# A change to a kernel

A Trainium2 kernel in raw Bass. Each change is traced through the code before it is run; then its result is given, and at the end why.

## The inputs

From the reference program:

~~~python
D_MODEL = 2048
BATCH = 1
SEQ = 512
DEPTH = 1
CHUNK = 64
Q_BLOCK = 128
ROPE_THETA = 10000.0
EPS = 1e-6
MIX_WIDTH = D_MODEL
HEAD_DIM = 128
A_WIDTH = MIX_WIDTH // 2
B_WIDTH = MIX_WIDTH - A_WIDTH
A_HEADS = A_WIDTH // HEAD_DIM
B_HEADS = B_WIDTH // HEAD_DIM
IDX_HEADS = 16
IDX_DIM = 64
TOPK_MAX = 256
SPLITS = (A_WIDTH, A_WIDTH, A_WIDTH, A_WIDTH, IDX_HEADS * IDX_DIM, IDX_DIM, IDX_HEADS,
          B_WIDTH, B_WIDTH, B_WIDTH, B_WIDTH)
N_IN = sum(SPLITS)
DEPTH_2 = 2
SB_HEADS = 8
SB_HEAD_DIM = 128
SB_WIDTH = SB_HEADS * SB_HEAD_DIM
POOL_WINDOWS = (2, 4, 8, 16)
POOL_GROUPS = len(POOL_WINDOWS)
POOL_WIDTH = D_MODEL - SB_WIDTH
POOL_GROUP_DIM = POOL_WIDTH // POOL_GROUPS
MIX_WIDTH_2 = SB_WIDTH + POOL_WIDTH
EVEN_IN = 4 * SB_WIDTH + 2 * POOL_WIDTH
BLOCK_Q = 128
RWKV_HEAD_DIM = 64
RWKV_HEADS = D_MODEL // RWKV_HEAD_DIM
DECAY_LORA = 96
ICLR_LORA = 96
GN_EPS = 64e-5
L2_EPS = 1e-12
LN_EPS = 1e-5
DEEPNORM_ALPHA = (2 * DEPTH_2) ** 0.25
def setup_inputs(seed=0):
    out = dict(first_inputs(seed))
    for name, value in second_inputs(seed + 1).items():
        if name != "x":
            out[name + "_2"] = value
    return out
def setup_inputs(seed=0):
    import zlib
    import numpy as np
    out = dict(_drawn_inputs(seed))
    spreads = {}
    factors = {'ada_b': 4.129,
     'norm_g': 8.0,
     'q_norm_g': 8.0,
     'k_norm_g': 8.0,
     'idx_k_norm_g': 8.0,
     'hgrn_lb_logits': 8.0,
     'hgrn_norm_g': 8.0,
     'ev_pool_scale_2': 4.14,
     'od_w1_2': 8.0,
     'od_w2_2': 8.0,
     'od_a0_2': 8.0,
     'od_k_k_2': 36.091,
     'od_k_a_2': 6.318,
     'od_gn_w_2': 6.85,
     'od_gn_b_2': 25.707}
    for name, (base, spread) in spreads.items():
        noise = np.random.default_rng([zlib.crc32(name.encode()), seed]).standard_normal(out[name].shape)
        drawn = base * np.exp(spread * noise) if base else spread * noise
        out[name] = jnp.asarray(drawn.astype(out[name].dtype))
    for name, factor in factors.items():
        out[name] = (out[name] * factor).astype(out[name].dtype)
    return out
~~~

## The kernel

This version passes the check below. Parts that the changes do not touch are left out, as marked.

~~~python
import math
from contextlib import ExitStack
import numpy as np
import concourse.bass as bass
from concourse import mybir
F32 = mybir.dt.float32
F32R = mybir.dt.float32r
I32 = mybir.dt.int32
ACT = mybir.ActivationFunctionType
ALU = mybir.AluOpType
AX = mybir.AxisListType
P = 128
SEQ = 512
D = 2048
KT = D // P
TB = SEQ // P
LORA = 96
KW_W = 256
SLOTS = 4
SKT = KT // SLOTS
GC = 512
HEADS = 8
HD = 128
IDX_HEADS, IDX_DIM, N_SEL = 16, 64, 128
CH = 64
NCH = SEQ // CH
PAIRS = KT
ADA_GROUPS = 3 * D // GC
RMS_EPS, LN_EPS, GN_EPS, L2_EPS = 1e-6, 1e-5, 64e-5, 1e-12
ALPHA = 4.0 ** 0.25
ATT_SCALE = HD ** -0.5
IDX_SCALE = IDX_DIM ** -0.5
WI_SCALE = IDX_HEADS ** -0.5
NEG = -1e30
INADMISSIBLE = -3.0e38
TAKEN = -3.3e38
G_KW = 0
G_QI = 1
G_ATT = G_QI + 2
G_HG = G_ATT + HEADS
G_OUT1 = G_HG + HEADS
G_EVA = G_OUT1 + 4
G_POOL = G_EVA + HEADS
G_OUT2 = G_POOL + 4
G_LORA = G_OUT2 + 4
G_RW = G_LORA + 1
G_OUT3 = G_RW + 16
GROUPS = G_OUT3 + 4
COLS = {}
_at = 0
for _name, _n in (("c", 16), ("ada_b", 48), ("norm_g", 16), ("qg", 1), ("kg", 1), ("ikg", 1), ("lb0", 8),
                  ("lb1", 8), ("hg", 1), ("pscale", 8), ("mu", 96), ("w0", 16), ("a0", 16), ("k_k", 16),
                  ("k_a", 16), ("r_k", 16), ("gn_w", 16), ("gn_b", 16), ("ln_g", 32), ("ln_b", 32), ("freq", 2)):
    COLS[_name] = _at
    _at += _n
NCOLS = _at
MATS = ("ident", "mean128", "mean64", "swap128", "swap64", "neg_suffix", "neg_ones", "later_only", "later_neg",
        "mean2048", "ones64", "strict64", "incl_each", "lev1", "lev1t", "lev2t", "lev3t", "lev4t", "lev5t", "lev6t")
NMATS = len(MATS)
PI_IN = float(np.nextafter(np.float32(math.pi), np.float32(0)))
def _two_pi_parts():
    a = math.floor(2 * math.pi * 64) / 64
    b = math.floor((2 * math.pi - a) * 2 ** 17) / 2 ** 17
    return a, b, 2 * math.pi - a - b
TWO_PI = _two_pi_parts()
BAND_W = P + 16
ROW_W = [P * (b + 1) for b in range(TB)]
ROW_O = [sum(ROW_W[:b]) for b in range(TB)]
COL_W = [SEQ - P * b for b in range(TB)]
COL_O = [sum(COL_W[:b]) for b in range(TB)]
CAUSAL = sum(ROW_W)
def wait(eng, sem, value):
    if not isinstance(value, int) or value > 0:
        eng.wait_ge(sem, value)
def tile(buf, i):
    return buf[:, bass.ds(i * SEQ, SEQ)]
def build(nc, xT, positions, cols_d, mats_d, causal_i_d, rows_d, band_d, wpool_d, lora_d, lora1_d, kw_d, ada_d, w_d, out):
    ctx = ExitStack()
    with ctx:
        def sb(name, shape, dt=F32):
            return ctx.enter_context(nc.sbuf_tensor(name, shape, dt))
        def sem(name):
            return ctx.enter_context(nc.semaphore(name))
        x1_d = nc.dram_tensor("x1_scratch", (KT, P, SEQ), F32).ap()
        rkvg_d = nc.dram_tensor("rkvg_scratch", (4, KT, P, SEQ), F32).ap()
        at = (nc.sbuf_base + 31) // 32 * 32
        WS = sb("WS", [P, (2 * KT + 4 * SKT) * SEQ])
        WS_AT = at
        def placed(name, shape, offset):
            return nc.alloc_sbuf_tensor_at(name, shape, F32R, offset=WS_AT + 4 * offset)
        XH = placed("XH", [P, KT * SEQ], 0)
        XL = placed("XL", [P, KT * SEQ], KT * SEQ)
        WH = [placed(f"WH{r}", [P, SKT, GC], (2 * KT + SKT * r) * SEQ) for r in range(2)]
        WL = [placed(f"WL{r}", [P, SKT, GC], (2 * KT + SKT * (2 + r)) * SEQ) for r in range(2)]
        X = sb("X", [P, KT * SEQ])
        RAW = [sb(f"RAW{r}", [P, SKT * GC]) for r in range(2)]
        NWK = 18
        WK = sb("WK", [P, NWK * SEQ])
        TBL = sb("TBL", [P, CAUSAL + 4 * SEQ])
        COL = sb("COL", [P, NCOLS])
        MOD = sb("MOD", [P, 48])
        LB = sb("LB", [P, 8])
        OMLB = sb("OMLB", [P, 8])
        MAT = sb("MAT", [P, NMATS * P])
        SMALL = sb("SMALL", [P, 128])
        CI = sb("CI", [P, 3 * P], I32)
        SC = sb("SC", [P, 8])
        OMU = sb("OMU", [P, 6 * KT])
        PJ = ctx.enter_context(nc.psum_tensor("PJ", [P, 4, SEQ], F32))
        AB = ctx.enter_context(nc.psum_tensor("AB", [P, 4, SEQ], F32))
        def mat(name):
            i = MATS.index(name)
            return MAT[:, i * P:(i + 1) * P]
        def col(name, i=0):
            return COL[:, bass.ds(COLS[name] + i, 1)]
        def wk(i, n=1):
            return WK[:, i * SEQ:(i + n) * SEQ]
        MASK = TBL[:, 0:CAUSAL]
        COS = TBL[:, CAUSAL:CAUSAL + SEQ]
        SIN = TBL[:, CAUSAL + SEQ:CAUSAL + 2 * SEQ]
        COSI = TBL[:, CAUSAL + 2 * SEQ:CAUSAL + 3 * SEQ]
        SINI = TBL[:, CAUSAL + 3 * SEQ:CAUSAL + 4 * SEQ]
        RESET = COSI
        BAND = TBL[:, 0:8 * BAND_W]
        WP = TBL[:, 8 * BAND_W:8 * BAND_W + SEQ]
# ... lines 126 to 129 left out
        ada_used = sem("ada_used")
        ada_added = sem("ada_added")
        ones_set = sem("ones_set")
        row_sum = sem("row_sum")
        row_out = sem("row_out")
        row_used = sem("row_used")
        silu_c = sem("silu_c")
        angles = sem("angles")
        x_sq = sem("x_sq")
        x_sq_used = sem("x_sq_used")
        x_sd = sem("x_sd")
        raw_in = [sem(f"raw_in{r}") for r in range(2)]
        wh_ready = sem("wh_ready")
        wl_ready = sem("wl_ready")
        slot_done = sem("slot_done")
        evac_a = sem("evac_a")
        evac_d = sem("evac_d")
        src_ready = sem("src_ready")
        xh_ready = sem("xh_ready")
        xl_ready = sem("xl_ready")
        table_in = sem("table_in")
        band_in = sem("band_in")
        S = {}
        def s(name):
            if name not in S:
                S[name] = sem(name)
            return S[name]
        for name in ("sq", "stat", "sd", "qn", "swapped", "roped", "scores", "masked", "expd", "probs", "pt_t",
                     "pt_a", "pt_d", "pv", "gs"):
            s("at_" + name)
        block = ctx.enter_context(nc.Block())
        ada_sum = lambda b: WS[:, b * SEQ:(b + 1) * SEQ]
        ada_row = lambda b: WS[0:1, (2 + b) * SEQ:(3 + b) * SEQ]
        SILU = SMALL[:, 32:48]
        ADA_PE = SKT - 1
        def ada_pe(pe, cg, b, squares=False):
            wait(pe, row_out, cg - 1)
            for k in range(SLOTS):
                pe.wait_ge(ada_in[k], 16 * cg + 16)
                for j in range(ADA_PE):
                    at = (k * SKT + j) * SEQ
                    m = nc.tensor.matmul(AB[0:1, 2 + b, :], SILU[:, SKT * k + j:SKT * k + j + 1], WK[:, at:at + SEQ],
                                         start=k == 0 and j == 0, stop=False)
                m.then_inc(ada_used, 1)
                if squares:
                    kt = SKT * (cg - 1) + k
                    pe.wait_ge(x_sq, kt + 1)
                    nc.tensor.matmul(AB[:, 0, :], mat("mean2048"), wk(16 + kt % 2), start=kt == 0,
                                     stop=kt == KT - 1).then_inc(x_sq_used, 1)
                if k == 0 and not (isinstance(cg, int) and cg == 0):
                    ada_columns(pe, cg - 1, 1 - b)
            pe.wait_ge(ada_added, SLOTS * cg + SLOTS)
            nc.tensor.matmul(AB[0:1, 2 + b, :], SC[:, 3:4], ada_sum(b), start=False, stop=True).then_inc(row_sum, 1)
        def ada_columns(pe, cg, b):
            pe.wait_ge(row_out, cg + 1)
            for n in range(4):
                m = nc.tensor.matmul(AB[:, 1, bass.ds(4 * cg + n, 1)], ada_row(b)[:, n * P:(n + 1) * P],
                                     mat("ident")[0:1, 0:1], start=True, stop=True)
            m.then_inc(row_used, 1)
        def ada_act(act, cg, b):
            act.wait_ge(row_sum, cg + 1)
            wait(act, row_used, cg - 1)
            nc.scalar.activation(ada_row(b), AB[0:1, 2 + b, :], ACT.Copy).then_inc(row_out, 1)
        def ada_dve(dve, cg, b):
            wait(dve, row_sum, cg - 1)
            for k in range(SLOTS):
                if k:
                    dve.drain()
                dve.wait_ge(ada_in[k], 16 * cg + 16)
                w, c = WK[:, (SKT * k + ADA_PE) * SEQ:SKT * (k + 1) * SEQ], SILU[:, SKT * k + ADA_PE:SKT * (k + 1)]
                if k == 0:
                    nc.vector.tensor_scalar(ada_sum(b), w, c, None, ALU.mult).then_inc(ada_added, 1)
                else:
                    nc.vector.scalar_tensor_tensor(ada_sum(b), w, c, ada_sum(b), ALU.mult,
                                                   ALU.add).then_inc(ada_added, 1)
        def narrow(buf, w):
            return buf[:, 0:SKT * w].rearrange("p (j n) -> p j n", j=SKT)
        def pe_slot(pe, G, k, refill=None, tiles=4, bank=None, width=P):
            bank = PJ if bank is None else bank
# ... lines 209 to 223 left out
        def pe_group(pe, G, steps=None, refill=None, tiles=4, bank=None, ago=0, width=P):
            wait(pe, evac_a, G - ago)
            wait(pe, evac_d, G - ago)
            for k in range(SLOTS):
                pe_slot(pe, G, k, refill, tiles, bank, width)
                if steps is not None:
                    steps(k)
            if steps is not None:
                steps(4)
        def act_split(act, G, k, w=GC):
            g = SLOTS * G + k
            wait(act, raw_in[k % 2], 16 * (2 * G + k // 2 + 1))
            wait(act, slot_done, g - 1)
            nc.scalar.activation(WH[k % 2][:, :, 0:w], narrow(RAW[k % 2], w), ACT.Copy).then_inc(wh_ready, 1)
        def dve_split(dve, G, k, w=GC):
            g = SLOTS * G + k
            wait(dve, wh_ready, g + 1)
            nc.vector.tensor_tensor(WL[k % 2][:, :, 0:w], narrow(RAW[k % 2], w),
                                    WH[k % 2][:, :, 0:w].bitcast(F32), ALU.subtract).then_inc(wl_ready, 1)
        s("lora_scaled")
        def dve_lora_split(dve, G, k):
            raw = narrow(RAW[k % 2], 4 * LORA)
            wait(dve, raw_in[k % 2], 16 * (2 * G + k // 2 + 1))
            for m in range(2):
                at = COLS["mu"] + KT * m + SKT * k
                nc.vector.tensor_tensor(raw[:, :, (2 + m) * LORA:(3 + m) * LORA], raw[:, :, m * LORA:(m + 1) * LORA],
                                        COL[:, at:at + SKT].unsqueeze(2).to_broadcast([P, SKT, LORA]), ALU.mult)
            dve.drain()
            nc.vector.tensor_tensor(raw[:, :, 0:2 * LORA], raw[:, :, 0:2 * LORA], raw[:, :, 2 * LORA:4 * LORA],
                                    ALU.subtract).then_inc(s("lora_scaled"), 1)
            dve_split(dve, G, k, 4 * LORA)
        def act_kw_split(act, G, k):
            act_split(act, G, k, KW_W)
        def dve_kw_split(dve, G, k):
            dve_split(dve, G, k, KW_W)
        def act_lora_split(act, G, k):
            act.wait_ge(s("lora_scaled"), k + 1)
            act_split(act, G, k, 4 * LORA)
# ... lines 262 to 295 left out
        def act_refill(act, e, src, G, tiles=range(KT)):
            for kt in tiles:
                wait(act, src_ready, KT * e + kt + 1)
                if kt % SKT == 0:
                    wait(act, slot_done, SLOTS * (G - 1) + kt // SKT + 1)
                nc.scalar.activation(tile(XH, kt), src(kt), ACT.Copy).then_inc(xh_ready, 1)
        def dve_refill(dve, e, src, tiles=range(KT)):
            for kt in tiles:
                wait(dve, xh_ready, KT * e + kt + 1)
                nc.vector.tensor_tensor(tile(XL, kt), src(kt), tile(XH, kt).bitcast(F32),
                                        ALU.subtract).then_inc(xl_ready, 1)
        def evac_act_plain(n0, n1, scale0=1.0):
            def f():
                if scale0 != 1.0:
                    nc.scalar.activation(wk(0), PJ[:, 0, :], ACT.Copy, scale=scale0)
                    nc.scalar.activation(wk(1), PJ[:, 1, :], ACT.Copy).then_inc(evac_a, 1)
                else:
                    nc.scalar.activation(WK[:, n0 * SEQ:n1 * SEQ].rearrange("p (b n) -> p b n", n=SEQ),
                                         PJ[:, n0:n1, :], ACT.Copy).then_inc(evac_a, 1)
            return f
        def evac_dve_plain(n0, n1):
            def f():
                nc.vector.tensor_copy(WK[:, n0 * SEQ:n1 * SEQ].rearrange("p (b n) -> p b n", n=SEQ),
                                      PJ[:, n0:n1, :]).then_inc(evac_d, 1)
            return f
        def transpose_blocks(dst, src):
            for t in range(TB):
                m = nc.tensor.transpose(dst[:, t * P:(t + 1) * P], src[:, t * P:(t + 1) * P], mat("ident"))
            return m
        def att_pe(pe, h, k):
            if k == 0:
                wait(pe, s("at_sq"), h + 1)
                wait(pe, s("mix_done"), h)
                for j in range(2):
                    nc.tensor.matmul(AB[:, j, :], mat("mean128"), wk(4 + j), start=True, stop=True)
                transpose_blocks(AB[:, 2, :], wk(2)).then_inc(s("at_stat"), 1)
            elif k == 1:
                wait(pe, s("at_qn"), h + 1)
                for j in range(2):
                    m = nc.tensor.matmul(AB[:, j, :], mat("swap128"), wk(j), start=True, stop=True)
                m.then_inc(s("at_swapped"), 1)
            elif k == 2:
                wait(pe, s("at_roped"), h + 1)
                for b in range(TB):
                    m = nc.tensor.matmul(AB[:, b, 0:ROW_W[b]], wk(4)[:, b * P:(b + 1) * P], wk(5)[:, 0:ROW_W[b]],
                                         start=True, stop=True)
                m.then_inc(s("at_scores"), 1)
            elif k == 3:
                wait(pe, s("at_probs"), h + 1)
                for b in range(TB):
                    for kb in range(b + 1):
                        m = nc.tensor.transpose(AB[:, kb, b * P:(b + 1) * P],
                                                WK[:, 10 * SEQ + ROW_O[b] + kb * P:10 * SEQ + ROW_O[b] + (kb + 1) * P],
                                                mat("ident"))
                m.then_inc(s("at_pt_t"), 1)
            else:
                wait(pe, s("at_pt_a"), h + 1)
                wait(pe, s("at_pt_d"), h + 1)
                for kb in range(TB):
                    m = nc.tensor.matmul(AB[:, 0, kb * P:SEQ], wk(9)[:, kb * P:(kb + 1) * P],
                                         wk(13 + kb)[:, kb * P:SEQ], start=kb == 0, stop=kb == TB - 1)
                m.then_inc(s("at_pv"), 1)
        def att_act(act, h, k):
            if k == 0:
                wait(act, s("at_stat"), h + 1)
                nc.scalar.activation(wk(6, 2).rearrange("p (b n) -> p b n", n=SEQ), AB[:, 0:2, :], ACT.Sqrt,
                                     bias=SC[:, 0:1]).then_inc(s("at_sd"), 1)
            elif k == 2:
                wait(act, s("at_masked"), h + 1)
                for b in range(TB):
                    a = WK[:, 10 * SEQ + ROW_O[b]:10 * SEQ + ROW_O[b] + ROW_W[b]]
                    m = nc.scalar.activation(a, a, ACT.Exp, bias=SMALL[:, b:b + 1], scale=ATT_SCALE,
                                             accum_out=SMALL[:, 4 + b:5 + b])
                m.then_inc(s("at_expd"), 1)
            elif k == 3:
                wait(act, s("at_pt_t"), h + 1)
                nc.scalar.activation(wk(13), AB[:, 0, :], ACT.Copy)
                nc.scalar.activation(wk(14)[:, P:SEQ], AB[:, 1, P:SEQ], ACT.Copy).then_inc(s("at_pt_a"), 1)
        def att_act_pre(act, h, G):
            nc.scalar.drain()
            nc.scalar.activation(wk(4, 2), wk(0, 2), ACT.Square).then_inc(s("at_sq"), 1)
            wait(act, evac_d, G + 1)
            wait(act, s("mix_done"), h)
            nc.scalar.activation(wk(8), wk(3), ACT.Silu).then_inc(s("at_gs"), 1)
        def att_dve(dve, h, k):
            if k == 0:
                wait(dve, s("at_stat"), h + 1)
                nc.vector.tensor_copy(wk(9), AB[:, 2, :])
                wait(dve, s("at_sd"), h + 1)
                nc.vector.reciprocal(wk(6, 2), wk(6, 2))
                dve.drain()
                nc.vector.scalar_tensor_tensor(wk(0), wk(0), col("qg"), wk(6), ALU.mult, ALU.mult)
                nc.vector.scalar_tensor_tensor(wk(1), wk(1), col("kg"), wk(7), ALU.mult,
                                               ALU.mult).then_inc(s("at_qn"), 1)
            elif k == 1:
                wait(dve, s("at_swapped"), h + 1)
                for j in range(2):
                    nc.vector.tensor_tensor(wk(6 + j), AB[:, j, :], SIN, ALU.mult)
                    nc.vector.tensor_tensor(wk(j), wk(j), COS, ALU.mult)
                dve.drain()
                nc.vector.tensor_tensor(wk(4, 2), wk(0, 2), wk(6, 2), ALU.add).then_inc(s("at_roped"), 1)
            elif k == 2:
                wait(dve, s("at_scores"), h + 1)
                for b in range(TB):
                    nc.vector.tensor_tensor(WK[:, 10 * SEQ + ROW_O[b]:10 * SEQ + ROW_O[b] + ROW_W[b]],
                                            AB[:, b, 0:ROW_W[b]], MASK[:, ROW_O[b]:ROW_O[b] + ROW_W[b]], ALU.add)
                dve.drain()
                for b in range(TB):
                    nc.vector.reduce_max(SMALL[:, 8 + b:9 + b],
                                         WK[:, 10 * SEQ + ROW_O[b]:10 * SEQ + ROW_O[b] + ROW_W[b]], AX.X)
                dve.drain()
                nc.vector.tensor_scalar(SMALL[:, 0:4], SMALL[:, 8:12], -ATT_SCALE, None,
                                        ALU.mult).then_inc(s("at_masked"), 1)
                wait(dve, s("at_expd"), h + 1)
                nc.vector.reciprocal(SMALL[:, 12:16], SMALL[:, 4:8])
                dve.drain()
                for b in range(TB):
                    a = WK[:, 10 * SEQ + ROW_O[b]:10 * SEQ + ROW_O[b] + ROW_W[b]]
                    m = nc.vector.tensor_scalar(a, a, SMALL[:, 12 + b:13 + b], None, ALU.mult)
                m.then_inc(s("at_probs"), 1)
            elif k == 3:
                wait(dve, s("at_pt_t"), h + 1)
                nc.vector.tensor_copy(wk(15)[:, 2 * P:SEQ], AB[:, 2, 2 * P:SEQ])
                nc.vector.tensor_copy(wk(16)[:, 3 * P:SEQ], AB[:, 3, 3 * P:SEQ]).then_inc(s("at_pt_d"), 1)
            else:
                wait(dve, s("at_pv"), h + 1)
                wait(dve, s("at_gs"), h + 1)
                nc.vector.tensor_tensor(tile(X, h), AB[:, 0, :], wk(8), ALU.mult).then_inc(s("mix_done"), 1)
        ix = lambda n: s("ix_" + n)
        for name in ("sq", "stat", "sd", "qn", "swapped", "roped", "key", "logits", "relu", "acc"):
            ix(name)
        def kw_pe(pe, k):
            if k == 0:
                wait(pe, ix("sq"), 1)
                nc.tensor.matmul(AB[:, 0, :], mat("mean64"), wk(4), start=True, stop=True)
                transpose_blocks(AB[:, 1, :], wk(1)).then_inc(ix("stat"), 1)
            elif k == 1:
                wait(pe, ix("qn"), 1)
                nc.tensor.matmul(AB[:, 0, :], mat("swap64"), wk(0), start=True,
                                 stop=True).then_inc(ix("swapped"), 1)
        def kw_act(act, k):
            if k == 0:
                wait(act, ix("stat"), 1)
                nc.scalar.activation(wk(6), AB[:, 0, :], ACT.Sqrt, bias=SC[:, 0:1]).then_inc(ix("sd"), 1)
        def kw_act_pre(act):
            nc.scalar.drain()
            nc.scalar.activation(wk(4), wk(0), ACT.Square).then_inc(ix("sq"), 1)
        def kw_dve(dve, k):
            if k == 0:
                wait(dve, ix("stat"), 1)
                nc.vector.tensor_scalar(wk(17), AB[:, 1, :], WI_SCALE, None, ALU.mult)
                wait(dve, ix("sd"), 1)
                nc.vector.reciprocal(wk(6), wk(6))
                dve.drain()
                nc.vector.scalar_tensor_tensor(wk(0), wk(0), col("ikg"), wk(6), ALU.mult,
                                               ALU.mult).then_inc(ix("qn"), 1)
            elif k == 1:
                wait(dve, ix("swapped"), 1)
                nc.vector.tensor_tensor(wk(6), AB[:, 0, :], SINI, ALU.mult)
                nc.vector.tensor_tensor(wk(8), wk(0), COSI, ALU.mult)
                dve.drain()
                nc.vector.tensor_tensor(wk(9), wk(8), wk(6), ALU.add).then_inc(ix("key"), 1)
        def qi_pe(pe, u, k):
            if k == 0:
# ... lines 460 to 463 left out
                for j in range(4):
                    m = nc.tensor.matmul(AB[:, j, :], mat("swap64"), wk(j), start=True, stop=True)
                m.then_inc(ix("swapped"), 1)
            elif k == 1:
                wait(pe, ix("roped"), u + 1)
                n = 0
                for hh in range(8):
# ... lines 471 to 479 left out
        def qi_act(act, u, k):
            if k == 1:
                for n in range(32):
                    b = n % 4
                    wait(act, ix("logits"), 32 * u + n + 1)
                    wait(act, ix("acc"), 32 * u + n - 1)
                    nc.scalar.activation(wk(13 + n % 2)[:, 0:ROW_W[b]], AB[:, n % 4, 0:ROW_W[b]], ACT.Relu,
                                         scale=IDX_SCALE).then_inc(ix("relu"), 1)
        def qi_dve(dve, u, k):
            if k == 0:
                wait(dve, ix("swapped"), u + 2)
                for j in range(4):
                    nc.vector.tensor_tensor(wk(4 + (j % 4)), AB[:, j, :], SINI, ALU.mult)
                    nc.vector.tensor_tensor(wk(j), wk(j), COSI, ALU.mult)
                dve.drain()
                nc.vector.tensor_tensor(wk(0, 4), wk(0, 4), wk(4, 4), ALU.add).then_inc(ix("roped"), 1)
            elif k == 1:
                for n in range(32):
# ... lines 498 to 515 left out
        def select_rounds(dve, n):
            for r in range(n):
                for b in range(1, TB):
                    a = WK[:, 10 * SEQ + ROW_O[b]:10 * SEQ + ROW_O[b] + ROW_W[b]]
                    nc.vector.max(SMALL[:, 16 + 8 * b:24 + 8 * b], a)
                dve.drain()
                for b in range(1, TB):
                    a = WK[:, 10 * SEQ + ROW_O[b]:10 * SEQ + ROW_O[b] + ROW_W[b]]
                    nc.vector.match_replace(a, SMALL[:, 16 + 8 * b:24 + 8 * b], a, TAKEN)
                dve.drain()
# ... lines 526 to 541 left out
        for name in ("sig", "forget", "logf", "sums", "exps", "scaled", "tok", "v", "kl", "prod", "state", "o",
                     "sq", "ms", "sd"):
            hg(name)
        chunked = lambda a: a.rearrange("p (c n) -> p c n", n=CH)
        halves = lambda a, w: a.rearrange("p (c n) -> p c n", n=w)
        def hg_act_pre(act, h, G):
            nc.scalar.drain()
            wait(act, evac_d, G + 1)
            wait(act, s("mix_done"), HEADS + h)
            nc.scalar.activation(wk(4), wk(0), ACT.Silu)
            nc.scalar.activation(wk(5), wk(3), ACT.Silu)
            nc.scalar.activation(wk(6), wk(1), ACT.Sigmoid).then_inc(hg("sig"), 1)
            wait(act, hg("forget"), h + 1)
            nc.scalar.activation(wk(7), wk(6), ACT.Ln).then_inc(hg("logf"), 1)
        def hg_act_decays(act, h):
            wait(act, hg("sums"), h + 1)
            nc.scalar.activation(wk(12), wk(11), ACT.Exp, scale=-1.0)
            nc.scalar.activation(wk(11), wk(11), ACT.Exp)
            nc.scalar.activation(wk(9), wk(9), ACT.Exp)
            nc.scalar.activation(wk(14), wk(14), ACT.Exp)
            nc.scalar.activation(wk(10), wk(10), ACT.Exp)
            nc.scalar.activation(wk(13), wk(8), ACT.Exp)
            nc.scalar.activation(SMALL[:, 16:24], wk(8)[:, CH - 1:SEQ:CH], ACT.Exp).then_inc(hg("exps"), 1)
        def hg_dve_pre(dve, h):
            wait(dve, hg("sig"), h + 1)
            nc.vector.tensor_scalar(wk(6), wk(6), OMLB[:, bass.ds(h, 1)], LB[:, bass.ds(h, 1)], ALU.mult,
                                    ALU.add).then_inc(hg("forget"), 1)
            dve.drain()
            nc.vector.tensor_scalar(wk(1), wk(6), -1.0, 1.0, ALU.mult, ALU.add)
        def hg_dve_decays(dve, h):
# ... lines 572 to 576 left out
            for w, t in ((CH, 9), (CH // 2, 14)):
                b4, t4 = halves(wk(8), w), halves(wk(t), w)
                mid = b4[:, :, w // 2 - 1:w // 2].to_broadcast([P, SEQ // w, w // 2])
                nc.vector.tensor_tensor(t4[:, :, 0:w // 2], mid, b4[:, :, 0:w // 2], ALU.subtract)
                nc.vector.tensor_tensor(t4[:, :, w // 2:w], b4[:, :, w // 2:w], mid, ALU.subtract)
            b4 = halves(wk(8), CH // 4)
            nc.vector.tensor_tensor(halves(wk(11), CH // 4), b4,
                                    b4[:, :, CH // 8 - 1:CH // 8].to_broadcast([P, 4 * NCH, CH // 4]), ALU.subtract)
            nc.vector.tensor_tensor(chunked(wk(10)), b3[:, :, CH - 1:CH].to_broadcast([P, NCH, CH]), b3,
                                    ALU.subtract).then_inc(hg("sums"), 1)
            wait(dve, hg("exps"), h + 1)
# ... lines 588 to 595 left out
        blocks = lambda a: a.rearrange("p (t n) -> p t n", n=P)
        level_mask = lambda l: CI[:, l * P:(l + 1) * P].unsqueeze(1).to_broadcast([P, TB, P])
        VP = lambda t: WK[:, 15 * SEQ + 2 * P * t:15 * SEQ + 2 * P * (t + 1)]
        ST = lambda c: WK[:, 6 * SEQ + c * P:6 * SEQ + (c + 1) * P]
        def hg_pe(pe, h, k):
            if k == 1:
# ... lines 602 to 605 left out
                for bank, z in ((2, 9), (3, 14)):
                    for t in range(TB):
                        ts = slice(t * P, (t + 1) * P)
                        m = nc.tensor.matmul(AB[:, bank, ts], wk(z)[:, ts], wk(z)[:, ts], start=True, stop=True)
                m.then_inc(hg("tok"), 1)
            elif k == 2:
                wait(pe, hg("v"), h + 1)
                wait(pe, hg("kl"), h + 1)
                for t in range(TB):
                    ts = slice(t * P, (t + 1) * P)
                    nc.tensor.matmul(AB[:, 2, ts], wk(12)[:, ts], wk(11)[:, ts], start=True, stop=True)
                for t in range(TB):
# ... lines 618 to 620 left out
            elif k == 3:
                wait(pe, hg("state"), h + 1)
                for t in range(TB):
                    ts = slice(t * P, (t + 1) * P)
                    nc.tensor.matmul(AB[:, 3, ts], wk(17)[:, ts], wk(9)[:, ts], start=True, stop=True)
                    for c in (2 * t, 2 * t + 1):
                        if c:
                            cs = slice(c * CH, (c + 1) * CH)
                            m = nc.tensor.matmul(AB[:, 3, cs], ST(c), wk(13)[:, cs], start=False,
                                                 stop=True, skip_group_check=True)
                m.then_inc(hg("o"), 1)
            elif k == 4:
                wait(pe, hg("sq"), h + 1)
                nc.tensor.matmul(AB[:, 0, :], mat("mean128"), wk(11), start=True, stop=True).then_inc(hg("ms"), 1)
        def hg_act(act, h, k):
            if k == 0:
# ... lines 637 to 640 left out
            elif k == 3:
                wait(act, hg("o"), h + 1)
                nc.scalar.activation(wk(10), AB[:, 3, :], ACT.Copy)
                nc.scalar.activation(wk(11), AB[:, 3, :], ACT.Square).then_inc(hg("sq"), 1)
            elif k == 4:
                wait(act, hg("ms"), h + 1)
                nc.scalar.activation(wk(12), AB[:, 0, :], ACT.Sqrt, bias=SC[:, 0:1]).then_inc(hg("sd"), 1)
        def hg_dve(dve, h, k):
            if k == 0:
                hg_dve_decays(dve, h)
            elif k == 1:
# ... lines 652 to 660 left out
                for half in range(2):
                    rows = slice(half * CH, (half + 1) * CH)
                    m = nc.vector.tensor_copy(
                        WK[rows, 15 * SEQ:17 * SEQ].rearrange("p (t c n) -> p t c n", c=2, n=P)[:, :, half, :],
# ... lines 665 to 677 left out
            elif k == 4:
                wait(dve, hg("sd"), h + 1)
                nc.vector.reciprocal(wk(12), wk(12))
                dve.drain()
                nc.vector.scalar_tensor_tensor(wk(10), wk(10), col("hg"), wk(12), ALU.mult, ALU.mult)
                dve.drain()
                nc.vector.tensor_tensor(tile(X, HEADS + h), wk(10), wk(5), ALU.mult).then_inc(s("mix_done"), 1)
        SUM, RSTD = TBL[:, 0:SEQ], TBL[:, SEQ:2 * SEQ]
        SQR = [TBL[:, (2 + i) * SEQ:(3 + i) * SEQ] for i in range(2)]
        for name in ("in", "added", "stored"):
            s("res_" + name)
        def out_act(act, g, n, gate, bank):
            def f():
                wait(act, s("res_added"), g)
                for j in (2, 3):
                    scale = MOD[:, bass.ds(32 + n + j, 1)] if gate else 1.0
                    m = nc.scalar.activation(wk(14 + j), bank[:, j, :], ACT.Copy, scale=scale)
                m.then_inc(evac_a, 1)
            return f
        def out_dve(dve, g, n, kind, bank, G):
            def f():
# ... lines 699 to 717 left out
                else:
                    dve.drain().then_inc(s("res_added"), 1)
                    for j in range(4):
                        nc.vector.tensor_tensor(SUM, SUM, tile(X, n + j), ALU.add)
                        dve.drain()
            return f
        for name in ("sum", "mean", "xc", "sq", "used", "sd", "scaled", "out"):
            s("ln_" + name)
        def ln_pe(pe, l):
            wait(pe, s("ln_sum"), l + 1)
            nc.tensor.matmul(AB[:, 0, :], mat("mean2048"), SUM, start=True, stop=True).then_inc(s("ln_mean"), 1)
            for kt in range(KT):
                wait(pe, s("ln_sq"), KT * l + kt + 1)
                nc.tensor.matmul(AB[:, 1, :], mat("mean2048"), SQR[kt % 2], start=kt == 0,
                                 stop=kt == KT - 1).then_inc(s("ln_used"), 1)
        def ln_act(act, l):
            for kt in range(KT):
                wait(act, s("ln_xc"), KT * l + kt + 1)
                wait(act, s("ln_used"), KT * l + kt - 1)
                nc.scalar.activation(SQR[kt % 2], tile(X, kt), ACT.Square).then_inc(s("ln_sq"), 1)
            wait(act, s("ln_used"), KT * (l + 1))
            nc.scalar.activation(RSTD, AB[:, 1, :], ACT.Sqrt, bias=SC[:, 1:2]).then_inc(s("ln_sd"), 1)
            for kt in range(KT):
                wait(act, s("ln_scaled"), KT * l + kt + 1)
                nc.scalar.activation(tile(X, kt), tile(X, kt), ACT.Identity, scale=col("ln_g", KT * l + kt),
                                     bias=col("ln_b", KT * l + kt)).then_inc(s("ln_out"), 1)
        def ln_dve(dve, l):
            dve.drain().then_inc(s("ln_sum"), 1)
            wait(dve, s("ln_mean"), l + 1)
            for kt in range(KT):
                nc.vector.tensor_tensor(tile(X, kt), tile(X, kt), AB[:, 0, :],
                                        ALU.subtract).then_inc(s("ln_xc"), 1)
            wait(dve, s("ln_sd"), l + 1)
            nc.vector.reciprocal(RSTD, RSTD)
            dve.drain()
            for kt in range(KT):
                nc.vector.tensor_tensor(tile(X, kt), tile(X, kt), RSTD, ALU.mult).then_inc(s("ln_scaled"), 1)
# ... lines 755 to 757 left out
        PK = lambda i, kb: WK[:, i * SEQ + COL_O[kb]:i * SEQ + COL_O[kb] + COL_W[kb]]
        BASE = 2 * HEADS
        def sb_act_pre(act, h, G):
            wait(act, evac_d, G + 1)
            wait(act, s("mix_done"), BASE + h)
            nc.scalar.activation(wk(16), wk(3), ACT.Silu).then_inc(sk("gs"), 1)
        def sb_pe(pe, h, k):
# ... lines 765 to 773 left out
            elif k == 2:
                wait(pe, sk("sp"), h + 1)
                for kb in range(TB):
                    more = kb < TB - 1
                    m = nc.tensor.matmul(AB[:, kb, kb * P:SEQ], mat("neg_suffix"), PK(10, kb), start=True,
                                         stop=not more)
                    if more:
# ... lines 781 to 789 left out
        def later_sum(kb):
            if kb == 2:
                return PK(10, 3)
            o = 13 * SEQ + (0 if kb == 0 else COL_W[1])
            return WK[:, o:o + COL_W[kb + 1]]
# ... lines 795 to 847 left out
        PBASE = BASE + HEADS
        def pool_act_pre(act, g, G):
            wait(act, evac_d, G + 1)
            wait(act, s("mix_done"), PBASE + g)
            nc.scalar.activation(wk(14, 2), wk(2, 2), ACT.Silu).then_inc(pk("gs"), 1)
# ... lines 853 to 878 left out
        def pool_act(act, g, k):
            if k == 0:
                wait(act, pk("u_t"), g + 1)
                nc.scalar.activation(wk(4), AB[:, 0, :], ACT.Copy).then_inc(pk("u_a"), 1)
            elif k == 1:
                wait(act, pk("pooled"), g + 1)
                nc.scalar.activation(blocks4(wk(6, 2)), AB[:, 2:4, :], ACT.Copy).then_inc(pk("copied"), 1)
        blocks4 = lambda a: a.rearrange("p (b n) -> p b n", n=SEQ)
        def pool_dve(dve, g, k):
            if k == 0:
                wait(dve, pk("u_t"), g + 1)
                nc.vector.tensor_copy(wk(5), AB[:, 1, :]).then_inc(pk("u_d"), 1)
            elif k == 2:
                wait(dve, pk("mixed"), g + 1)
                wait(dve, pk("gs"), g + 1)
                for d in range(2):
                    nc.vector.scalar_tensor_tensor(tile(X, HEADS + 2 * g + d), AB[:, d, :], col("pscale", 2 * g + d),
                                                   wk(14 + d), ALU.mult, ALU.mult)
                dve.drain().then_inc(s("mix_done"), 1)
        s("mix_scaled")
        ZERO = SC[:, 5:6]
        def mix_act(act, e, k, G):
            for kt in range(SKT * k, SKT * (k + 1)):
                wait(act, xl_ready, KT * e + kt - 7)
                nc.scalar.activation(wk(4 + kt % 8), tile(X, kt), ACT.Identity, bias=ZERO,
                                     scale=OMU[:, bass.ds(KT * (e - 3) + kt, 1)]).then_inc(s("mix_scaled"), 1)
            act_refill(act, e, lambda kt: wk(4 + kt % 8), G, range(SKT * k, SKT * (k + 1)))
        def mix_dve(dve, e, k):
            for kt in range(SKT * k, SKT * (k + 1)):
                mixed = wk(4 + kt % 8)[:, 1:SEQ]
                wait(dve, s("mix_scaled"), KT * (e - 5) + kt + 1)
                nc.vector.scalar_tensor_tensor(mixed, tile(X, kt)[:, 0:SEQ - 1], col("mu", KT * (e - 3) + kt),
                                               mixed, ALU.mult, ALU.add).then_inc(src_ready, 1)
            dve_refill(dve, e, lambda kt: wk(4 + kt % 8), range(SKT * k, SKT * (k + 1)))
        TW, TA = TBL[:, 4 * SEQ:5 * SEQ], TBL[:, 5 * SEQ:6 * SEQ]
        s("rk_stored")
        def lora_act(act):
            nc.scalar.activation(blocks4(wk(12, 2))[0:LORA], AB[0:LORA, 2:4, :], ACT.Copy).then_inc(evac_a, 1)
        def lora_dve(dve):
            dve.wait_ge(evac_a, G_LORA + 1)
            for m, t in enumerate((TW, TA)):
                nc.vector.tensor_copy(t[0:LORA, 0:1], AB[0:LORA, m, 0:1])
                nc.vector.tensor_tensor(t[0:LORA, 1:SEQ], AB[0:LORA, m, 1:SEQ], wk(12 + m)[0:LORA, 0:SEQ - 1], ALU.add)
            dve.drain().then_inc(evac_d, 1)
        def rw_act(act, n, bank):
            def f():
                wait(act, s("rk_stored"), 16 * n)
                nc.scalar.activation(blocks4(wk(0, 2)), bank[:, 0:2, :], ACT.Copy).then_inc(evac_a, 1)
            return f
        def rw_dve(dve, n, bank):
            def f():
                wait(dve, s("rk_stored"), 16 * n)
                nc.vector.tensor_copy(blocks4(wk(2, 2)), bank[:, 2:4, :]).then_inc(evac_d, 1)
            return f
        def ws(i, n=1):
            buf, first = ((WS, 0) if i < 48 else (RAW[0], 48) if i < 52 else (RAW[1], 52) if i < 56 else
                          (TBL, 54) if i < 58 else (WK, 42))
            return buf[:, (i - first) * SEQ:(i - first + n) * SEQ]
# ... lines 937 to 952 left out
        T_K, T_D, T_E, T_VT = 20, 22, 24, 26
        T_KT, T_DT, T_ET, T_VV = 28, 30, 32, 34
        T_N, T_L, T_X, T_Y, T_W = 36, (38, 40), 42, 44, 46
        T_P, T_Q, T_F = 40, 42, 46
        T_KE, T_R1, T_GG, T_S, T_RE, T_REFF, T_BV, T_RD = 48, 50, 52, 54, 56, 57, 58, 59
        T_O, T_O2 = T_EBP, T_EN
        DEC, DECN = SMALL[:, 80:88], SMALL[:, 88:96]
        LW2 = TBL[0:LORA, SEQ:SEQ + 2 * P]
        LEVELS = 5
# ... lines 962 to 969 left out
        def wv_pool(pool, p):
            pool.wait_ge(wv("nt_sb"), p + 1)
            for i in range(LEVELS):
                if i == 1:
                    pool.wait_ge(wv("xy"), 11 * p + 2)
                if i >= 2:
                    pool.wait_ge(wv("wm"), 10 * p + 2 * i - 2)
                nc.gpsimd.tensor_tensor(by_mat(ws(T_L[i % 2], 2)), by_mat(ws(T_N, 2)), mats8(f"lev{i + 2}t"),
                                        ALU.mult).then_inc(wv("lmask"), 1)
        def wv_load(sp, p):
            for m in range(4):
                sp.dma_start(ws(m), rkvg_d[m, bass.ds(p, 1), :, :].rearrange("a p n -> (a p) n")
                             ).then_inc(wv("in"), 16)
        def wv_load_lora(sp, p):
            sp.dma_start(LW2.rearrange("p (j n) -> p j n", j=2),
                         lora_d.rearrange("p (j n) -> p j n", j=2)[:, :, bass.ds(p * P, P)]
                         ).then_inc(wv("lw_in"), 16)
        def pe_inputs(pe, q, part):
            if part == 1:
                pe.wait_ge(wv("lw_in"), 16 * q + 16)
                nc.tensor.matmul(bank(6), LW2[:, 0:P], TW[0:LORA, :], start=True, stop=True)
                nc.tensor.matmul(bank(7), LW2[:, P:2 * P], TA[0:LORA, :], start=True,
                                 stop=True).then_inc(wv("lora"), 1)
            elif part == 2:
                pe.wait_ge(wv("kksq"), q + 1)
                pe.wait_ge(wv("sig"), q + 1)
                nc.tensor.matmul(bank(6), mat("ones64"), ws(T_NORM), start=True, stop=True).then_inc(wv("ss"), 1)
        def act_inputs(act, q, part):
            if part == 1:
                act.wait_ge(wv("kk"), q + 1)
# ... lines 1000 to 1016 left out
        def dve_inputs(dve, q, part):
            V, STT, TS = nc.vector.tensor_tensor, nc.vector.scalar_tensor_tensor, nc.vector.tensor_scalar
            if part == 0:
                dve.wait_ge(wv("in"), 64 * q + 64)
                TS(ws(T_KK), ws(T_KEY), col("k_k", q), None, ALU.mult).then_inc(wv("kk"), 1)
            elif part == 2:
                dve.wait_ge(wv("sig"), q + 1)
# ... lines 1024 to 1049 left out
        def products(b, lhs, rhs, done, width=P):
            for c in range(NCH):
                o = bc(b, c) if width == P else bank(b)[:, c * width:(c + 1) * width]
                m = nc.tensor.matmul(o, lhs(c), rhs(c), start=True, stop=True)
            m.then_inc(done, 1)
        def pe_matrices(pe, q, piece):
# ... lines 1056 to 1078 left out
            elif piece == 8:
                nc.tensor.matmul(bank(3), mat("ones64"), ws(T_BONUS), start=True, stop=True).then_inc(wv("bonus"), 1)
        def act_matrices(act, q):
            for i, (dst, b) in enumerate(((T_KT, 4), (T_DT, 6), (T_VV, 4), (T_ET, 6))):
                act.wait_ge(wv("tok"), 4 * q + i + 1)
                nc.scalar.activation(two(ws(dst, 2)), banks(b), ACT.Copy).then_inc(wv("tok_sb"), 1)
            act.wait_ge(wv("nt"), q + 1)
            nc.scalar.activation(two(ws(T_N, 2)), banks(4), ACT.Copy).then_inc(wv("nt_sb"), 1)
        def dve_rr(dve, q):
            nc.vector.tensor_tensor(ws(T_RR), ws(T_R), ws(T_EB), ALU.mult).then_inc(wv("rr"), 1)
        def dve_first_blocks(dve, q):
            V = nc.vector.tensor_tensor
# ... lines 1091 to 1101 left out
        def dve_masks(dve, q):
            V = nc.vector.tensor_tensor
            dve.wait_ge(wv("bt"), q + 1)
            V(by_mat(ws(T_KE, 2)), bm(4), mats8("strict64"), ALU.mult)
            dve.wait_ge(wv("gh"), 2 * q + 2)
            incl = mat("incl_each")[:, 0:CH].unsqueeze(1).to_broadcast([P, NCH, CH])
            V(chunked(ws(T_RD)), chunked(bank(6)), incl, ALU.mult)
            V(chunked(ws(T_RE)), chunked(bank(7)), incl, ALU.mult)
            dve.drain().then_inc(wv("bt_sb"), 1)
        def dve_last_inputs(dve, q):
            V = nc.vector.tensor_tensor
            dve.wait_ge(wv("bonus"), q + 1)
            V(ws(T_BV), bank(3), ws(T_V), ALU.mult).then_inc(wv("bv"), 1)
            nc.vector.tensor_copy(DEC, DECN)
            V(ws(T_GS), ws(T_G), ws(T_SG), ALU.mult)
            dve.drain().then_inc(wv("free"), 1)
        def wv_pe(pe, p, more):
# ... lines 1119 to 1157 left out
            O = lambda c: bank(3)[:, c * CH:(c + 1) * CH]
# ... lines 1159 to 1175 left out
            pe.wait_ge(wv("o"), p + 1)
            nc.tensor.matmul(bank(2), mat("mean64"), ws(T_O), start=True, stop=True).then_inc(wv("omean"), 1)
            if more:
                pe_matrices(pe, p + 1, 7)
            pe.wait_ge(wv("osq"), p + 1)
            nc.tensor.matmul(bank(2), mat("mean64"), ws(T_O2), start=True, stop=True).then_inc(wv("ovar"), 1)
            if more:
                pe_matrices(pe, p + 1, 8)
        def state(c):
            return wc(T_GG, 0) if c == 1 else wc(T_S, c)
# ... lines 1186 to 1212 left out
        def wv_dve(dve, p, more):
            V, STT = nc.vector.tensor_tensor, nc.vector.scalar_tensor_tensor
# ... lines 1215 to 1258 left out
        RSET = TBL[:, 0:SEQ]
# ... lines 1260 to 1279 left out
            def w_load_narrow(G, weights, w):
                for k in range(SLOTS):
                    wait(sp, wl_ready, SLOTS * G + (k - 1))
                    sp.dma_start(RAW[k % 2][:, 0:SKT * w], weights[k]).then_inc(raw_in[k % 2], 16)
            def w_load_lora(G):
                for k in range(SLOTS):
                    sp.wait_ge(wl_ready, SLOTS * G + (k - 1))
                    sp.dma_start(narrow(RAW[k % 2], 4 * LORA)[:, :, 0:2 * LORA],
                                 lora1_d[k].rearrange("p (j n) -> p j n", j=SKT)).then_inc(raw_in[k % 2], 16)
            def w_load(G, first=G_QI):
                for k in range(SLOTS):
                    sp.wait_ge(wl_ready, SLOTS * G + (k - 1))
                    sp.dma_start(RAW[k % 2][:, :], w_d[bass.ds(G - first, 1), k, :, :].rearrange("a p n -> (a p) n")
                                 ).then_inc(raw_in[k % 2], 16)
# ... lines 1294 to 1317 left out
        def _(pool):
            pool.wait_ge(ix("roped"), 2)
            pool.dma_start(RESET, rows_d[:, 0:SEQ]).then_inc(table_in, 16)
            pool.wait_ge(s("mix_done"), HEADS)
# ... lines 1322 to 1374 left out
            def pe_out(G0, refill, steps=None):
                pe_group(pe, G0, refill=refill, bank=PJ, ago=1, steps=steps)
                pe_group(pe, G0 + 1, bank=AB, ago=1)
                with pe.Fori(1, 2) as i:
                    pe_group(pe, G0 + 2 * i, bank=PJ, ago=1)
                    pe_group(pe, G0 + 2 * i + 1, bank=AB, ago=1)
            def last_hg_pe(k):
                for j in ((0, 1), (2, 3, 4), (), (), ())[k]:
                    hg_pe(pe, HEADS - 1, j)
# ... lines 1384 to 1456 left out
            def act_out(G0, done, gate, next_split=act_split):
                with act.Fori(0, 1) as i:
                    for j, bank in enumerate((PJ, AB)):
                        act_group(act, G0 + 2 * i + j, out_act(act, done + 2 * i + j, 8 * i + 4 * j, gate, bank))
                for j, bank in enumerate((PJ, AB)):
                    act_group(act, G0 + 2 + j, out_act(act, done + 2 + j, 8 + 4 * j, gate, bank),
                              next_split=next_split if j else act_split)
# ... lines 1464 to 1511 left out
        def _(dve):
# ... lines 1513 to 1604 left out
            def dve_out(G0, done, kind, next_split=dve_split):
                with dve.Fori(0, 1) as i:
                    for j, bank in enumerate((PJ, AB)):
                        G = G0 + 2 * i + j
                        dve_group(dve, G, out_dve(dve, done + 2 * i + j, 8 * i + 4 * j, kind, bank, G))
                for j, bank in enumerate((PJ, AB)):
                    G = G0 + 2 + j
                    dve_group(dve, G, out_dve(dve, done + 2 + j, 8 + 4 * j, kind, bank, G),
                              next_split=next_split if j else dve_split)
# ... lines 1614 to 1660 left out
            with dve.Fori(0, 1) as i:
                for j, b in enumerate((PJ, AB)):
                    G = G_OUT3 + 2 * i + j
                    dve_group(dve, G, out_dve(dve, 8 + 2 * i + j, 8 * i + 4 * j, 3, b, G))
            for j, b in enumerate((PJ, AB)):
                G = G_OUT3 + 2 + j
# ... lines 1667 to 1682 left out
        low = (k >> l == m >> l) & ((k >> (l - 1)) % 2 == 1) & ((m >> (l - 1)) % 2 == 0)
# ... lines 1684 to 1702 left out
def by_channel(v):
    return np.ascontiguousarray(np.asarray(v).reshape(-1, P).T)
def pack_group(w):
    n = w.shape[1]
    return np.ascontiguousarray(w.reshape(SLOTS, SKT, P, n).transpose(0, 2, 1, 3).reshape(SLOTS, P, SKT * n))
def pack(x, c, positions, ada_w, ada_b, norm_g, w_in, q_norm_g, k_norm_g, idx_k_norm_g, hgrn_lb_logits,
# ... lines 1709 to 1712 left out
    cols = np.concatenate(
        [by_channel(c), by_channel(ada_b), by_channel(norm_g), by_channel(q_norm_g), by_channel(k_norm_g),
         by_channel(np.tile(np.asarray(idx_k_norm_g).reshape(-1), 2)), by_channel(hgrn_lb_logits),
# ... lines 1716 to 1721 left out
    def put(columns):
        nonlocal at
        w[at] = pack_group(columns)
        at += 1
    def padded(width, *parts):
        z = np.zeros((D, width), np.float32)
        for first, a in parts:
            z[:, first:first + a.shape[1]] = a
        return z
# ... lines 1731 to 1761 left out
def kernel(**inputs):
    import concourse.bacc as _bacc
    from concourse.bass_utils import run_bass_kernel_spmd as _run
    nc = _bacc.Bacc("TRN2", target_bir_lowering=False, num_devices=1)
    arrays = pack(**{k: np.asarray(v) for k, v in inputs.items()})
    args = [nc.dram_tensor(n, a.shape, mybir.dt.from_np(a.dtype), kind="ExternalInput").ap()
            for n, a in arrays.items()]
    out = nc.dram_tensor("out", (KT, P, SEQ), F32, kind="ExternalOutput").ap()
    build(nc, *args, out)
    r = _run(nc, [arrays], core_ids=[0])
    return np.ascontiguousarray(r.results[0]["out"].reshape(D, SEQ).T)[None]
~~~

## The check

Each version is built for the chip and then run in the instruction-level simulator with its race detector on. The run must end, and the outputs must be finite and agree with the reference within bounds. A version can fail by a data race, a semaphore race, a deadlock, NaN or inf, wrong values, a read of memory that it has not written, or a refusal by the build. The simulator fills memory that was never written with NaN and refuses most reads of bytes that still belong to an earlier tile. The race detector takes semaphore waits and drains, with what follows from them, as order. Queue order serves between TensorE's matmuls and transposes, except in the row-tile case below; on another engine it does not order a compute instruction's write after an earlier compute instruction's read, whatever the distance. It also counts as data races, when nothing orders them, two engines on one PSUM bank and 32-partition quadrant, reads included; two matmuls from different row tiles of one tiling mode into one bank and quadrant; and two Pool instructions in which different Q7 cores both read or both write the same 16 partitions, the cores being counted from each operand's start partition. A wait on an engine's compute instruction covers its earlier compute instructions. Most reads of SBUF or PSUM bytes last written under another tensor's name are refused, padding included.

## Change 1, to the kernel above

~~~diff
--- before.py
+++ after.py
@@ -154,7 +154,7 @@
             if name not in S:
                 S[name] = sem(name)
             return S[name]
-        for name in ("sq", "stat", "sd", "qn", "swapped", "roped", "scores", "masked", "expd", "probs", "pt_t",
+        for name in ("sq", "stat", "sd", "roped", "scores", "masked", "expd", "probs", "pt_t",
                      "pt_a", "pt_d", "pv", "gs"):
             s("at_" + name)
         block = ctx.enter_context(nc.Block())
@@ -329,11 +329,6 @@
                 for j in range(2):
                     nc.tensor.matmul(AB[:, j, :], mat("mean128"), wk(4 + j), start=True, stop=True)
                 transpose_blocks(AB[:, 2, :], wk(2)).then_inc(s("at_stat"), 1)
-            elif k == 1:
-                wait(pe, s("at_qn"), h + 1)
-                for j in range(2):
-                    m = nc.tensor.matmul(AB[:, j, :], mat("swap128"), wk(j), start=True, stop=True)
-                m.then_inc(s("at_swapped"), 1)
             elif k == 2:
                 wait(pe, s("at_roped"), h + 1)
                 for b in range(TB):
@@ -385,13 +380,16 @@
                 nc.vector.reciprocal(wk(6, 2), wk(6, 2))
                 dve.drain()
                 nc.vector.scalar_tensor_tensor(wk(0), wk(0), col("qg"), wk(6), ALU.mult, ALU.mult)
-                nc.vector.scalar_tensor_tensor(wk(1), wk(1), col("kg"), wk(7), ALU.mult,
-                                               ALU.mult).then_inc(s("at_qn"), 1)
+                nc.vector.scalar_tensor_tensor(wk(1), wk(1), col("kg"), wk(7), ALU.mult, ALU.mult)
+                dve.drain()
             elif k == 1:
-                wait(dve, s("at_swapped"), h + 1)
-                for j in range(2):
-                    nc.vector.tensor_tensor(wk(6 + j), AB[:, j, :], SIN, ALU.mult)
-                    nc.vector.tensor_tensor(wk(j), wk(j), COS, ALU.mult)
+                low, high = slice(0, P // 2), slice(P // 2, P)
+                qk = lambda i, part: wk(i, 2)[part].rearrange("p (j n) -> p j n", j=2)
+                pair = lambda t, part: t[part].unsqueeze(1).to_broadcast([part.stop - part.start, 2, SEQ])
+                nc.vector.scalar_tensor_tensor(qk(6, low), qk(0, high), -1.0, pair(SIN, high), ALU.mult, ALU.mult)
+                nc.vector.tensor_tensor(qk(6, high), qk(0, low), pair(SIN, low), ALU.mult)
+                dve.drain()
+                nc.vector.tensor_tensor(qk(0, slice(0, P)), qk(0, slice(0, P)), pair(COS, slice(0, P)), ALU.mult)
                 dve.drain()
                 nc.vector.tensor_tensor(wk(4, 2), wk(0, 2), wk(6, 2), ALU.add).then_inc(s("at_roped"), 1)
             elif k == 2:
~~~

### Trace

1. The diff, hunk by hunk.
 - Names list: `"qn"` and `"swapped"` leave the eager `at_` semaphores. `s()` still makes a name on demand.
 - `att_pe`: the `elif k == 1` branch goes. With it go its wait on `at_qn`, two `swap128` matmuls into AB banks 0 and 1, and the increment of `at_swapped`.
 - `att_dve`, `k == 0`: the second `scalar_tensor_tensor` loses its `at_qn` increment, and a `dve.drain()` follows.
 - `att_dve`, `k == 1`: the wait on `at_swapped` and the reads of AB go. Two half-partition products into `wk(6, 2)`, a drain, a product of `wk(0, 2)` with COS, and the kept drain and add take their place.

2. Names. Is any printed user of `at_qn` or `at_swapped` left? The wait and increment of `at_qn` are both removed, and so are those of `at_swapped`. The `ix("qn")` and `ix("swapped")` semaphores carry another prefix. No orphaned wait appears in the printed lines.

3. DVE operands. Are the new operands legal? `qk(6, low)` is partitions 0 to 63 of WK, shape [64, 2, 512]. The inputs are `qk(0, high)` and `pair(SIN, high)`, both SBUF and both starting at partition 64. The second product reads `qk(0, low)` and `pair(SIN, low)`, both from partition 0, and writes at partition 64. The Trainium skill's VectorE page warns of two SBUF inputs that start in different quadrants; here each instruction's inputs share a quadrant. The later steps of each pattern run along the free dimension inside a row: steps 512 and 1, or 0 and 1 for the broadcast. Element counts are 64 x 2 x 512 on every side. The `-1.0` is an immediate. Nothing here refuses.

4. DVE ordering. Is there a hazard between the new instructions? At `k == 0` the reciprocal writes `wk(6, 2)`, a drain follows, and the two `scalar_tensor_tensor` read `wk(6)` and `wk(7)` and write `wk(0)` and `wk(1)`. The new drain stands before `k == 1` overwrites `wk(6, 2)` and reads `wk(0, 2)`. The two half products write disjoint partitions of `wk(6, 2)` and only read `wk(0, 2)`. A drain then precedes the in-place COS product on `wk(0, 2)`, and the last drain precedes the add. Each read-after-write and write-after-read has a drain in it, so this closes.

5. Cross-engine order without the removed handshake. PE at `k == 2` writes AB banks 0 to 3. ACT's Sqrt read of banks 0 and 1 increments `at_sd`; DVE waits for `at_sd`, and its own read of bank 2 precedes in its queue. `at_roped` comes after both, and PE `k == 2` waits for `at_roped` at h + 1. DVE's write of `wk(4, 2)` comes after `at_stat`, which follows PE's reads of `wk(4)` and `wk(5)`. That order holds.

6. Values. Does the half swap give what `swap128` gave? The new form is -q_high x SIN[high] below and q_low x SIN[low] above. It matches if the matrix holds the sign and SIN repeats over the two halves. The constants and the table lines are left out, so this stays open and no verdict rests on it.

7. PE dispatch. With the branch gone, where does `k == 1` go in `att_pe`? The chain now reads `if k == 0`, `elif k == 2`, `elif k == 3`, and then `else:`. That `else` was meant for `k == 4`, but it has no test of its own. `pe_group` runs `for k in range(SLOTS)` with `steps(k)` and then `steps(4)`, so steps see 0, 1, 2, 3, 4. The lines that bind `att_pe` to `steps` are left out; but the old code needed `att_pe` called with 1 to run the swap at all, and the diff alters no caller. So `att_pe(pe, h, 1)` takes the `else`.

8. What that call emits for h = 0. The lines are `wait(pe, s("at_pt_a"), h + 1)` and `wait(pe, s("at_pt_d"), h + 1)`: both waits want 1. These precede the PV matmuls into AB bank 0, and PE stops at the first wait. `at_pt_a` is incremented only by ACT at `k == 3`, after `wait(act, s("at_pt_t"), h + 1)`. `at_pt_t` is incremented only by PE at `k == 3`, which is later in PE's own stream than the blocked wait. The value is still 0 on the first head, so no earlier count can pass it.

9. Is there another way out? DVE does get through its `k == 1` now without PE and raises `at_roped` to 1. It then waits at `k == 2` for `at_scores`, which PE raises only in its `k == 2` branch, behind the stop. DVE stands there. ACT waits at `k == 2` for `at_masked`, which DVE gives only after `at_scores`. All three engines stand, whichever order they reach these points in. Later heads, `k == 4` and everything after are never reached.

10. The other dispatchers. `att_act` has branches for 0, 2 and 3 and no `else`, so `k == 1` does nothing there. `att_dve` keeps its `k == 1` branch, so its `else` still means 4. Only `att_pe` is misrouted.

11. Weighing. The DVE arithmetic is legal and ordered by drains; its sign against the unseen constants is open, but it would show only in the outputs. The wait on `at_pt_a` in the first head is certain on every schedule and comes before any output: PE waits for something that only its own later instructions can cause. No race or unwritten read among the changed lines is met sooner. The forecast is that the simulation stops in a deadlock in attention head 0.

Verdict before the run: it deadlocks (chance of passing: 3 in 100).

### Result

The version deadlocked.

~~~text
DeadlockException: Deadlock detected!
simulate(): machine quiescent with 17 timeline(s) still parked — deadlock:
  Core 0: DVE waits for PE, PE waits for ACT, ACT waits for DVE.
  The program has branches, so an instruction said to be still to come may never run.
  Core 0: DVE is stuck at I-10370 (TensorTensor, kernel.py:398): at_scores (Sem134) is 0 and must be >= 1. PE I-1790 (Matmult, kernel.py:335) would add 1, but comes 57 instructions after I-1730
~~~

## Trying a fix

Steps 7 to 9 found this fault. The DVE is stuck on `at_scores` (0, needs 1); PE I-1790 would raise it, 57 instructions after I-1730. The bare `else` needs its own `k == 4` test, so that `k == 1` emits nothing.

~~~diff
--- before.py
+++ after.py
@@ -344,5 +344,5 @@
                                                 mat("ident"))
                 m.then_inc(s("at_pt_t"), 1)
-            else:
+            elif k == 4:
                 wait(pe, s("at_pt_a"), h + 1)
                 wait(pe, s("at_pt_d"), h + 1)
~~~

PE now emits nothing at `k == 1` and reaches the scores matmuls once `at_roped` is raised; the PV matmuls run only at 4, so `at_pv` rises once per head. Steps 4 and 5 leave the order closed, and the patch adds no count or space. The open risk is the one in step 6: the sign and layout of `swap128` and SIN rest on left-out lines, and a mismatch would now show as wrong values. Chance of passing: 86 in 100.

The patched version passed the check.

The pass confirms that with `elif k == 4:` the program runs to its end in the simulator and agrees within bounds, so the half swap fits SIN; the patched version was not run on a chip. The patch cures the fault, adds no order and gives up nothing of the change. An explicit empty branch for `k == 1` in `att_pe` would serve as well.

## Why change 1 failed

The deciding rule comes from the code: each engine's stream is in order, and a wait needs an increment that can still come. Before the change the `k == 1` branch kept that step out of the bare `else`, so PE reached the waits for the PV operands only after its own score matmuls and transposes. A chip would hang too (not run); the Trainium skill's page on hangs names unsatisfiable semaphore waits as a cause.

The trace in hindsight. Steps 7 to 9 decided it, and they hold. Step 7 inferred the left-out binding of `att_pe` to `steps` from the old branch, and the result bears that inference out. The doubt of step 6, whether the signed half swap equals `swap128`, is settled for the simulator: the patched version keeps that arithmetic and agrees within bounds. The same pass supports steps 3 to 5 in the simulator only; nothing of it was run on a chip.

To carry over. When a branch is removed from an `if`/`elif` chain that a caller steps through by number and that ends in a bare `else`, check where the removed number now lands and which waits it then emits early.
